# A change to a kernel

A Trainium2 kernel in raw Bass. Each change is traced through the code before it is run; then its result is given, and at the end why.

## The inputs

From the reference program:

~~~python
D_MODEL = 1024
BATCH = 1
SEQ = 256
DEPTH = 1
N_HEADS_ATTN = 8
HEAD_DIM = 64
ATTN_WIDTH = N_HEADS_ATTN * HEAD_DIM
IDX_HEADS = 8
IDX_DIM = 32
TOPK_MAX = 256
Q_BLOCK = 128
CONV_WIDTH = D_MODEL - ATTN_WIDTH
CONV_GROUPS = 8
CONV_K = 3
MIX_WIDTH = ATTN_WIDTH + CONV_WIDTH
ROPE_THETA = 500000.0
ROPE_DIM = HEAD_DIM // 4
D_FF = ((-(-8 * D_MODEL // 3)) + 255) // 256 * 256
DEEPNORM_ALPHA = (2.0 * DEPTH) ** 0.25
DEEPNORM_BETA = (8.0 * DEPTH) ** -0.25
EPS = 1e-5
NEG_INF = -1e30
IN_SPLITS = (ATTN_WIDTH, HEAD_DIM, HEAD_DIM, IDX_HEADS * IDX_DIM, IDX_DIM, IDX_HEADS,
             CONV_WIDTH, CONV_WIDTH, CONV_WIDTH)
IN_COLS = sum(IN_SPLITS)
DEPTH_2 = 2
N_MIXERS = 4
N_PER_MIXER = tuple((DEPTH_2 - m + N_MIXERS - 1) // N_MIXERS for m in range(N_MIXERS))
PLE_DIM = 256
ROPE_THETA_2 = 10000.0
EPS_2 = 1e-6
D_FF_2 = (-((-8 * D_MODEL) // 3) + 255) // 256 * 256
GLA_HEADS = 4
GLA_DK = D_MODEL // 2
GLA_DV = D_MODEL
GLA_HK = GLA_DK // GLA_HEADS
def setup_inputs(seed=0):
    out = dict(first_inputs(seed))
    for name, value in second_inputs(seed + 1).items():
        if name != "x":
            out[name + "_2"] = value
    return out
def setup_inputs(seed=0):
    import zlib
    import numpy as np
    out = dict(_drawn_inputs(seed))
    spreads = {}
    factors = {'ple_norm_2': 5.684,
     'gla_b_gate_f_2': 8.0,
     'gla_b_gate_b_2': 8.0,
     'diff_g_q_2': 3.644,
     'diff_g_k_2': 3.703,
     'diff_lam_q1_2': 2.864,
     'diff_lam_k1_2': 5.567,
     'diff_lam_k2_2': 6.176,
     'diff_g_sub_2': 2.796}
    for name, (base, spread) in spreads.items():
        noise = np.random.default_rng([zlib.crc32(name.encode()), seed]).standard_normal(out[name].shape)
        drawn = base * np.exp(spread * noise) if base else spread * noise
        out[name] = jnp.asarray(drawn.astype(out[name].dtype))
    for name, factor in factors.items():
        out[name] = (out[name] * factor).astype(out[name].dtype)
    return out
~~~

## The kernel

This version passes the check below. Parts that the changes do not touch are left out, as marked.

~~~python
from contextlib import ExitStack
import numpy as np
import concourse.bass as bass
from concourse import mybir
F32 = mybir.dt.float32
F32R = mybir.dt.float32r
ALU = mybir.AluOpType
ACT = mybir.ActivationFunctionType
AX = mybir.AxisListType.X
P = 128
T = 256
D = 1024
KT = D // P
# ... lines 14 to 28 left out
SLAB = 4096
# ... lines 30 to 34 left out
ROWS_B = [("norm_mix_2", 16), ("norm_ffn_2", 16), ("ple_norm_2", 16), ("gla_b_gate_f_2", 4),
# ... lines 36 to 38 left out
    at, n = {}, 0
    for name, k in rows:
        at[name] = n
        n += k
    return at, n
COL_A, NA = column_of(ROWS_A)
COL_B, NB = column_of(ROWS_B)
# ... lines 46 to 48 left out
def shape_constants():
# ... lines 50 to 68 left out
        put("sin_" + tag, sin)
    tri = np.where(p[None, :] <= p[:, None], 0.0, NEG)
    put("causal", np.concatenate([tri, np.zeros((P, P)), tri], 1))
# ... lines 72 to 78 stand in the diff
        self.name, self.n, self.cols, self.tiles, self.dmas = name, n, cols, tiles, dmas
        self.by, self.split, self.loop, self.ahead, self.ring = by, by == "split", loop, ahead, ring
        self.slot = slot
# ... lines 82 to 96 stand in the diff
        Phase("diff_q", 2, SLAB, 4, 1), Phase("diff_k", 2, SLAB, 4, 1), Phase("diff_v", 2, SLAB, 2, 1),
        Phase("out2", 2, SLAB, 4, 1), *ffn(2), *ple(2),
    ]
# ... lines 100 to 102 left out
    slot_dmas, last = [0, 0], [None, None]
    for ph in phases:
        ph.s0, ph.j0, ph.tile0, ph.used0 = len(slabs), used["split"] // 4, tile, used[ph.by]
        if ph.slot is None:
            ph.slot = 1 - slot
        ph.landed, ph.free = [], []
        for _ in range(ph.n):
            used[ph.by] += 4 if ph.split else 1
            tile += ph.tiles
            if ph.ring:
                slot = (ph.slot + _) % 2
                slot_dmas[slot] += ph.dmas if ph.by != "pool" else 0
                ph.landed.append(16 * slot_dmas[slot])
                ph.free.append(last[slot])
                last[slot] = (ph.by, used[ph.by])
                slabs.append(last[slot])
    for n, ph in enumerate(phases):
        ph.next = next((q for q in phases[n + 1:] if q.split), None) if ph.ahead else None
    return phases
PHASES = plan()
PH = {ph.name: ph for ph in PHASES}
class At:
    def __init__(self, i, it=None, b=None):
        self.i, self.it, self.b = i, it, b
        self.parity = i % 2 if it is None else (1 + b) % 2
# ... lines 128 to 132 left out
    def lin(self, base, per):
        return base + self.i * per if self.it is None else self.it * (2 * per) + (base + (1 + self.b) * per)
def rounds(eng, ph, body):
    pairs = (ph.n - 2) // 2 if ph.loop else 0
    if not pairs:
        for i in range(ph.n):
            body(At(i))
        return
    body(At(0))
    with eng.Fori(0, pairs) as it:
        for b in range(2):
            body(At(it * 2 + (1 + b), it, b))
    for i in range(1 + 2 * pairs, ph.n):
        body(At(i))
def wait(eng, sem, value):
    if not isinstance(value, int) or value > 0:
        eng.wait_ge(sem, value)
class Steps:
    def __init__(self, eng, own):
        self.eng, self.own, self.n = eng, own, {}
    def seen(self, sem, k=1):
        self.n[sem.name] = self.n.get(sem.name, 0) + k
    def next(self, sem, k=1):
        self.seen(sem, k)
        self.eng.wait_ge(sem, self.n[sem.name])
    def again(self, sem=None, less=0):
        sem = sem or self.own
        wait(self.eng, sem, self.n.get(sem.name, 0) - less)
    def did(self, ins, sem=None):
        sem = sem or self.own
        self.seen(sem)
        ins.then_inc(sem, 1)
    def link(self, ins, sem=None):
        self.did(ins, sem)
        self.again(sem)
class Banks:
    def __init__(self, pe):
        self.pe, self.n, self.last = pe, {}, {}
    def settle(self, b):
        if b.name in self.last:
            self.pe.wait_ge(*self.last[b.name])
    def claim(self, b, sem):
        self.settle(b)
        self.n[sem.name] = self.n.get(sem.name, 0) + 1
        self.last[b.name] = (sem, self.n[sem.name])
        return self.n[sem.name]
    def skip(self, b, sem, total):
        self.n[sem.name] = max(self.n.get(sem.name, 0), total)
        self.last[b.name] = (sem, total)
def build(nc, a, out, stop=None):
    ctx = ExitStack()
    with ctx:
# ... lines 185 to 189 left out
        def sb(name, words, dt=F32, at=None):
            o = taken[0] if at is None else at
            if at is None:
                taken[0] += (words + 7) // 8 * 8
            assert o + words <= ARENA, (name, o + words)
            place[name] = o
            return nc.alloc_sbuf_tensor_at(name, [P, words], dt, offset=BASE + 4 * o)
# ... lines 197 to 201 left out
        cols_a, cols_b = sb("cols_a", NA), sb("cols_b", NB)
# ... lines 203 to 215 left out
        res = sb("res", KT * T)
        om = sb("om", KT * T)
        ohi, olo = sb("ohi", KT * T, F32R), sb("olo", KT * T, F32R)
        p_hi, p_lo = sb("p_hi", 2 * 2 * T, F32R), sb("p_lo", 2 * 2 * T, F32R)
        mean = sb("mean", T)
        sq_sum = sb("sq_sum", T)
# ... lines 222 to 224 left out
        U = place["acthi"]
        xin, pin = sb("xin", 2048, at=place["work"]), sb("pin", 1024, at=U + 9600)
        rows_a, rows_b, rows_c = (sb(f"rows_{n}", P, at=U + 1024 + P * i) for i, n in enumerate("abc"))
        early = [sb(f"early{i}", SLAB, at=U + 1408 + SLAB * i) for i in range(2)]
# ... lines 229 to 236 left out
        score, kept = sb("score", 384, at=U + 10248), sb("kept", 384, at=U + 10632)
        mix_sq = sb("mix_sq", KT * T, at=U)
        W = place["work"]
# ... lines 240 to 245 stand in the diff
        g_o = sb("g_o", 2048, at=U)
        g_v, g_r = sb("g_v", 2048, at=U + 2048), sb("g_r", 2048, at=U + 4096)
        g_la = [sb(f"g_la{d}", 1024, at=U + 6144 + 1024 * d) for d in range(2)]
        g_b = [sb(f"g_b{d}", 1024, at=U + 8192 + 1024 * d) for d in range(2)]
        g_ke = [sb(f"g_ke{d}", 1024, at=W + 1024 * d) for d in range(2)]
# ... lines 251 to 253 left out
        O = place["om"]
# ... lines 255 to 265 left out
        G = [ctx.enter_context(nc.psum_tensor(f"gemm{i}", [P, 512], F32)) for i in range(4)]
        X = [ctx.enter_context(nc.psum_tensor(f"aux{i}", [P, 512], F32)) for i in range(4)]
        def sem(name):
# ... lines 269 to 275 stand in the diff
        set_zero = sem("set_zero")
        hi_ready, lo_ready = sem("hi_ready"), sem("lo_ready")
# ... lines 278 to 280 left out
        dve_read = sem("dve_read")
# ... lines 282 to 284 left out
        om_ready, ohi_ready, olo_ready = sem("om_ready"), sem("ohi_ready"), sem("olo_ready")
        sq_ready, stat_done, sd_ready = sem("sq_ready"), sem("stat_done"), sem("sd_ready")
        squares_summed = sem("squares_summed")
# ... lines 288 to 319 left out
        def B(name, t=0, n=1):
            return cols_b[:, COL_B[name] + t:COL_B[name] + t + n]
        def tl(buf, t, n=1, w=T):
            if isinstance(t, int):
                return buf[:, t * w:(t + n) * w]
            return buf[:, bass.ds(t * w, n * w)]
        def bc(ap, n):
            w = ap.shape[1]
            return ap.rearrange("p (r n) -> p r n", r=1).to_broadcast([P, n, w])
# ... lines 329 to 339 stand in the diff
            return v[:, :, c0 + i * n:c0 + (i + 1) * n] if isinstance(i, int) else v[:, :, bass.ds(i * n + c0, n)]
        def flat(slot, k, n):
            buf = raw[slot] if isinstance(slot, int) else slot
            return buf[:, 0:k * n].rearrange("p (k n) -> p k n", k=k)
        w_in, ada = a["w_in"][0], a["w_ada"][0]
# ... lines 345 to 347 left out
        def gate_up(wg, cg, wu, cu):
# ... lines 349 to 352 left out
        def down(w):
# ... lines 354 to 368 left out
        sources = {
            **{f"ada{i}": columns(ada, 512 * i) for i in range(12)},
            "in_q": columns(w_in, 0), "in_idx": idx_slab, "in_v": v_slab,
            "in_gc": columns(w_in, C_GC), "in_hc": columns(w_in, C_HC), "in_gb": columns(w_in, C_GB),
            "out0": columns(a["w_out"][0], 0),
            "gate_up0": gate_up(a["w_gate"][0], 0, a["w_up"][0], 0), "down0": down(a["w_down"][0]),
# ... lines 375 to 380 left out
        for k in (1, 2):
            f_in, w_p = a["ffn_w_in_2"][k - 1], a["ple_w_proj_2"][k - 1]
            sources[f"gate_up{k}"] = gate_up(f_in, 0, f_in, F)
            sources[f"down{k}"] = down(a["ffn_w_out_2"][k - 1])
            sources[f"ple_proj{k}"] = lambda i, slot, w_p=w_p: [(flat(slot, 2, D), kmaj(w_p, 0, D))]
            sources[f"ple_gate{k}"] = columns(a["ple_w_gate_2"][k - 1], 0)
        def on(name):
            return stop is None or PH[name].s0 < PH[stop].s0
# ... lines 389 to 395 stand in the diff
            if at.it is not None:
                return ph, At(at.i + 1, at.it, at.b + 1)
# ... lines 398 to 400 left out
        reader_done = {"split": lo_ready, "dve": dve_summed, "pool": pool_summed, "pe": z_done}
        block = ctx.enter_context(nc.Block())
        @block.sync
        def _(sp):
            sp.dma_start(rows_c[0:KT, :], a["c"][0].rearrange("(r n) -> r n", n=P)).then_inc(c_in, 16)
            sp.dma_start(ident, a["shape_constants"][:, 0:P]).then_inc(c_in, 16)
            for ph in PHASES:
                if not on(ph.name):
                    break
                if ph.by == "pool":
                    continue
                if not ph.ring:
# ... lines 413 to 415 left out
                    for dst, src in sources[ph.name](0, early[i]):
                        sp.dma_start(dst, src).then_inc(early_in[i], 16)
# ... lines 418 to 420 left out
                def load(at, ph=ph):
                    slot = (ph.slot + at.parity) % 2
                    if ph.free[0 if at.it is not None else at.i] is not None:
                        by = {f[0] for f in (ph.free[1:] if at.it is not None else [ph.free[at.i]])}
                        assert len(by) == 1
                        done = reader_done[by.pop()]
                        sp.wait_ge(done, at.of([f[1] if f else 0 for f in ph.free]))
                    for dst, src in sources[ph.name](at.i, slot):
                        sp.dma_start(dst, src).then_inc(landed[slot], 16)
# ... lines 430 to 436 left out
        def _(pool):
# ... lines 438 to 441 left out
            def rope_cosines(r):
                src, tiles, cos = ((2, (0, 1), "cos_q"), (4, (2, 3), "cos_q"), (8, (4, 7), None), (8, (5, 6), "cos_i"))[r]
                pool.wait_ge(rope_src, src)
                if r == 0:
                    pool.wait_ge(const_in, 16)
                if cos:
                    me.did(pool.tensor_tensor(v3(tl(rope_out, tiles[0], 2), 2), v3(tl(rope_in, tiles[0], 2), 2),
# ... lines 449 to 452 left out
            if on("in_q"):
                pool.wait_ge(res_in, 4)
                pool.wait_ge(mod_set, 1)
                for t in range(KT):
                    me.did(pool.tensor_scalar(tl(om, t), tl(res, t), mod[:, 8 + t:9 + t], mod[:, t:t + 1],
                                              ALU.mult, ALU.add), om_ready)
# ... lines 459 to 462 left out
            def sum_slab(i):
                ph = PH[f"ada{i}"]
                w = raw[ph.slot]
                me.next(scaled_by_c)
                me.link(pool.tensor_tensor(w[:, 0:2048], w[:, 0:2048], w[:, 2048:4096], ALU.add))
                me.link(pool.tensor_tensor(w[:, 0:1024], w[:, 0:1024], w[:, 1024:2048], ALU.add))
# ... lines 469 to 481 stand in the diff
                    sum_slab(i)
            def ffn(k):
                ph = PH[f"gate_up{k}"]
                n0 = FT * k
                def body(at):
                    for j in range(2):
                        n = at.lin(n0 + j, 2)
                        t = at.lin(j, 2)
                        wait(pool, silu_done, n + 1)
                        wait(pool, up_in, n + 1)
                        wait(pool, actlo_ready, n - 1)
                        pool.tensor_tensor(tl(prod, j), tl(sg, j), tl(ut, j), ALU.mult).then_inc(prod_done, 1)
                        if not (isinstance(t, int) and t == 0):
                            wait(pool, acthi_ready, n)
                            pool.tensor_tensor(tl(actlo, t - 1), tl(prod, 1 - j), tl(acthi, t - 1).bitcast(F32),
                                               ALU.subtract).then_inc(actlo_ready, 1)
                rounds(pool, ph, body)
                wait(pool, acthi_ready, n0 + FT)
                pool.tensor_tensor(tl(actlo, FT - 1), tl(prod, 1), tl(acthi, FT - 1).bitcast(F32),
                                   ALU.subtract).then_inc(actlo_ready, 1)
            SQ_BEFORE = {"gla_z": 4 + 4 + 4, "gate_up1": GH, "gate_up2": 4}
            def skip_squares(name):
                me.seen(sq_ready, SQ_BEFORE[name])
            def sum_squares():
                me.next(sq_ready, 2)
                me.did(pool.tensor_tensor(sq_sum[:, :], tl(sq, 0), tl(sq, 1), ALU.add))
                for t in range(2, KT):
                    me.next(sq_ready)
# ... lines 510 to 515 stand in the diff
                    if t == 0:
                        me.next(pp_ready, KT)
                    if t >= 2:
                        pool.wait_ge(ple_added, KT * (k - 1) + t - 1)
                    me.did(pool.tensor_tensor(tl(prod, t % 2), tl(sg, t % 2), tl(pp, t), ALU.mult), ple_prod)
            def late_tiles(n):
                pool.wait_ge(sd_ready, (5, 6)[n])
                for t in (4, 6):
                    me.did(pool.tensor_tensor(v3(tl(res, t, 2), 2), v3(tl(res, t, 2), 2), bc(rstd[:, 0:T], 2),
                                              ALU.mult), late_scaled)
            if on("gate_up0"):
                late_tiles(0)
                ffn(0)
            if on("gla_z"):
                late_tiles(1)
                skip_squares("gla_z")
                sum_squares()
# ... lines 533 to 545 left out
                    me.did(pool.tensor_tensor(tl(g_r, 2 * h, 2), tl(g_o, 2 * h, 2), tl(g_r, 2 * h, 2), ALU.mult), gated)
            if on("gate_up1"):
                skip_squares("gate_up1")
# ... lines 549 to 555 stand in the diff
            if on("diff_v"):
                for r in range(8):
                    me.next(qk_normed)
# ... lines 559 to 562 left out
                                              ALU.mult), qk_cos)
            if on("gate_up2"):
                skip_squares("gate_up2")
# ... lines 566 to 572 stand in the diff
            me = Steps(act, act_step)
            act.wait_ge(c_ready_t, 1)
            me.did(act.activation(c_act[:, :], X[3][:, 48:56], ACT.Silu), c_ready)
# ... lines 576 to 587 left out
            me.seen(setup_t)
            for n, bank in enumerate((X[0], X[1], X[2], G[1])):
                me.next(setup_t)
                me.did(act.activation(tl(res, n, w=512), bank[:, :], ACT.Copy), res_in)
# ... lines 592 to 595 left out
            def split(ph, at, q):
                slot, w = (ph.slot + at.parity) % 2, ph.cols // 4
                hslot = (ph.j0 + at.parity) % 2
                if q == 0:
                    act.wait_ge(landed[slot], at.of(ph.landed))
                act.activation(whi[hslot][:, q * w:(q + 1) * w], raw[slot][:, q * w:(q + 1) * w],
                               ACT.Copy).then_inc(hi_ready, 1)
            def ahead(ph, at, q):
# ... lines 604 to 606 left out
                if q == 0:
                    wait(act, tile_done, at.lin(ph.tile0, ph.tiles))
                split(*nxt, q)
            def prep(order=range(KT), free=None, squares=False, then=None):
                if free:
                    wait(act, tile_done, free)
                for t in order:
                    me.next(om_ready)
                    me.did(act.activation(tl(ohi, t), tl(om, t), ACT.Copy), ohi_ready)
                    if then:
                        then(t)
                    if squares:
                        me.did(act.activation(tl(sq, t), tl(res, t), ACT.Square), sq_ready)
# ... lines 620 to 647 left out
            def evac(dst_of, sem_, scale_of=None):
                def one(ph, at, t):
                    wait(act, tile_done, at.lin(ph.tile0 + t + 1, ph.tiles))
                    bank, n = bank_of(ph, at, t)
                    kw = {"scale": scale_of(t)} if scale_of else {}
                    me.did(act.activation(dst_of(at, t), bank[:, 0:n], ACT.Copy, **kw), sem_)
                return one
            def gemm(name, one=None, after=None):
                if not on(name):
                    return
                ph = PH[name]
                def body(at):
                    for t in range(ph.tiles):
                        for q in quarters(ph, t):
                            ahead(ph, at, q)
                        if one:
                            one(ph, at, t)
                        if after:
                            after(at, t)
                rounds(act, ph, body)
            def scale_by_c(i):
                ph = PH[f"ada{i}"]
                act.wait_ge(side_in, 16 * (POOL_SLABS.index(i) + 1))
                for k in range(KT):
                    w = raw[ph.slot][:, 512 * k:512 * (k + 1)]
                    ins = act.activation(w, w, ACT.Copy, scale=c_act[:, k:k + 1])
                me.did(ins, scaled_by_c)
# ... lines 675 to 679 left out
            if on("ada4"):
                scale_by_c(4)
# ... lines 682 to 688 left out
            if on("ada6"):
                scale_by_c(5)
            gemm("in_hc")
# ... lines 692 to 702 stand in the diff
                            ap = logit[:, 384 * (i % 2) + c0:384 * (i % 2) + c0 + n]
                            ins = act.activation(ap, ap, ACT.Exp, bias=neg_max[:, 2 * (i % 2) + qt:2 * (i % 2) + qt + 1],
                                                 accum_out=sums[:, 2 * (i % 2) + qt:2 * (i % 2) + qt + 1])
                        me.did(ins, exp_done)
                    if i >= 1:
# ... lines 708 to 710 left out
                        me.did(act.activation(tl(prob_t, (i - 1) % 2, w=384), G[2 + (i - 1) % 2][:, 0:384],
                                              ACT.Copy), pt_ready)
            if on("out0"):
                group_root((0, 1), mixed, mix_sq, 1.0 / HD, 0, X[0:2],
                           lambda: [split(PH["out0"], At(0), q) for q in range(4)])
                prep(order=(0, 1, 2, 3))
            gemm("out0")
            def layer_norm(n, squares):
                for t in range(0, KT, 2):
                    me.next(centered)
                    me.did(act.activation(tl(sq, t, 2), tl(res, t, 2), ACT.Square), sq_ready)
                root(X[1], T, 1.0 / D, 0, rstd[:, 0:T])
                g, b = (fold[:, 16:24], fold[:, 24:32]) if n == 0 else (A("ln2_g", 0, 8), A("ln2_b", 0, 8))
                prep(free=PH["out0" if n == 0 else "down0"].tile0 + 8)
                for t in range(KT + 1):
                    if t < KT:
                        me.did(act.activation(tl(res, t), tl(res, t), ACT.Identity, bias=b[:, t:t + 1],
                                              scale=g[:, t:t + 1]), res_ready)
                    if squares and t:
                        me.again(res_ready, less=int(t < KT))
                        me.did(act.activation(tl(sq, t - 1), tl(res, t - 1), ACT.Square), sq_ready)
            def ffn(k):
                if not on(f"gate_up{k}"):
                    return
                n0 = FT * k
                def high(n, t, j):
                    wait(act, prod_done, n + 1)
                    act.activation(tl(acthi, t), tl(prod, j), ACT.Copy).then_inc(acthi_ready, 1)
                def after(at, t):
                    if t % 2 == 0:
                        return
                    j = t // 2
                    n, m = at.lin(n0 + j, 2), at.lin(j, 2)
                    wait(act, gate_in, n + 1)
                    wait(act, prod_done, n - 1)
                    act.activation(tl(sg, j), tl(gt, j), ACT.Silu).then_inc(silu_done, 1)
                    if not (isinstance(m, int) and m == 0):
# ... lines 748 to 754 stand in the diff
            if on("gla_z"):
                layer_norm(1, True)
# ... lines 757 to 770 left out
            ph = PH["gla_v"]
# ... lines 772 to 784 left out
            if on("out1"):
# ... lines 786 to 788 left out
                for h in range(GH):
                    me.next(kt_done)
                    me.did(act.activation(kd_tok[:, :], G[1][:, :], ACT.Copy), kt_ready)
                for h in range(GH):
                    act.wait_ge(go_read, GH)
                    me.did(act.activation(tl(g_sq, 2 * h, 2), tl(g_o, 2 * h, 2), ACT.Square), sq_ready)
                roots([(G[n], g_rs[:, 512 * n:512 * n + 512]) for n in range(2)], 1.0 / GDV, 1)
                prep(free=PH["gla_r"].tile0 + 8)
            gemm("out1")
            def rms(free, full):
                prep(free=free, squares=True)
                root(X[0], T + 2 if full else T, 1.0 / D, 1, rstd[:, 0:T + 2 if full else T])
# ... lines 801 to 807 stand in the diff
                    n = KT * (k - 1) + 4 * at.i + t
                    act.wait_ge(ple_in, n + 1)
                    wait(act, ple_prod, n - 1)
                    act.activation(tl(sg, t % 2), tl(gt, t % 2), ACT.Sigmoid).then_inc(ple_sig, 1)
                gemm(f"ple_gate{k}", after=after)
            if on("gate_up1"):
                rms(PH["out1"].tile0 + 8, False)
            ffn(1)
            ple(1)
            if on("diff_q"):
                rms(PH["ple_gate1"].tile0 + 8, True)
            for base, name in ((0, "diff_q"), (4, "diff_k")):
                def after(at, t, base=base):
                    buf = d_q if base == 0 else d_k
                    if t % 2 == 1:
# ... lines 823 to 826 left out
                        me.did(act.activation(tl(d_sq, r % 2, w=512), tl(buf, 2 * (r - base), 2), ACT.Square), qk_sq)
# ... lines 828 to 832 left out
                gemm(name, after=after)
# ... lines 834 to 861 left out
        def _(dve):
            me = Steps(dve, dve_step)
            def low(ph, at, q):
                slot, w = (ph.slot + at.parity) % 2, ph.cols // 4
                hslot = (ph.j0 + at.parity) % 2
                dve.wait_ge(hi_ready, at.lin(4 * ph.j0 + q + 1, 4))
                dve.tensor_tensor(wlo[hslot][:, q * w:(q + 1) * w], raw[slot][:, q * w:(q + 1) * w],
                                  whi[hslot][:, q * w:(q + 1) * w].bitcast(F32), ALU.subtract).then_inc(lo_ready, 1)
            def gemm(name, one=None, after=None):
                if not on(name):
                    return
                ph = PH[name]
                def body(at):
                    for t in range(ph.tiles):
                        nxt = follow(ph, at)
                        if nxt is not None and on(nxt[0].name):
                            for q in quarters(ph, t):
                                low(*nxt, q)
                        if one:
                            wait(dve, tile_done, at.lin(ph.tile0 + t + 1, ph.tiles))
                            one(at, t, bank_of(ph, at, t)[0])
                        if after:
                            after(at, t)
                rounds(dve, ph, body)
            def prep(make, order=range(KT), free=None):
                if free:
                    wait(dve, tile_done, free)
                def rest(t):
                    me.next(ohi_ready)
                    me.did(dve.tensor_tensor(tl(olo, t), tl(om, t), tl(ohi, t).bitcast(F32), ALU.subtract), olo_ready)
                last = None
                for t in order:
                    me.did(make(t), om_ready)
                    if last is not None:
                        rest(last)
                    last = t
                rest(last)
            def modulate(i):
                ph = PH[f"ada{i}"]
                if ph.ring:
                    src, came = raw[ph.slot], (landed[ph.slot], ph.landed[0])
                else:
                    src, came = early[i - 2], (early_in[i - 2], 16)
                acc = tl(macc, mod_half(i), w=512)
                dve.wait_ge(*came)
                wait(dve, mod_done, half_free(i))
# ... lines 908 to 927 left out
            if on("in_q"):
                for q in range(4):
                    low(PH["in_q"], At(0), q)
                for t in range(KT):
                    dve.wait_ge(om_ready, t + 1)
# ... lines 933 to 995 left out
            def short_conv(at, t, bank):
                u = upad[:, (T + 2) * t:(T + 2) * (t + 1)]
                me.next(gc_ready)
                me.link(dve.tensor_tensor(u[:, 2:T + 2], bank[:, 0:T], tl(gc, t), ALU.mult), dve_read)
                me.link(dve.tensor_scalar(tl(conv, t), u[:, 0:T], A("conv_w", t), None, ALU.mult))
                for j in (1, 2):
                    me.link(dve.scalar_tensor_tensor(tl(conv, t), u[:, j:j + T], A("conv_w", 4 * j + t), tl(conv, t),
                                                     ALU.mult, ALU.add))
            gemm("in_hc", short_conv)
            if on("in_gb"):
                me.again(idx_acc)
                me.link(dve.tensor_tensor(kept[:, :], score[:, :], C("causal", 384), ALU.add))
# ... lines 1008 to 1016 left out
                me.did(dve.tensor_tensor(allow[:, :], allow[:, :], C("causal", 384), ALU.add))
# ... lines 1018 to 1020 left out
            def group_make(src, buf, gain):
                def make(t):
                    if t % 2 == 0:
# ... lines 1024 to 1030 stand in the diff
                me.again()
                for i in range(NH + 2):
                    if i < NH:
# ... lines 1034 to 1037 left out
                        me.link(dve.scalar_tensor_tensor(lg, G[i % 2][:, 0:384], HD ** -0.5, allow[:, :],
                                                         ALU.mult, ALU.add), score_read)
# ... lines 1040 to 1043 left out
                    if i in MOD_STEPS:
                        modulate(MOD_STEPS[i])
# ... lines 1046 to 1057 left out
                me.link(dve.tensor_tensor(mod[:, 16:48], X[3][:, 16:48], A("b_ada", 16, 32), ALU.add), mod_read)
                me.link(dve.tensor_scalar(mod[:, 32:40], mod[:, 32:40], 1.0, None, ALU.add))
                me.did(dve.tensor_tensor(fold[:, 0:8], A("ln1_g", 0, 8), mod[:, 32:40], ALU.mult))
                me.link(dve.tensor_tensor(fold[:, 8:16], A("ln1_b", 0, 8), mod[:, 32:40], ALU.mult))
                me.did(dve.tensor_tensor(fold[:, 8:16], fold[:, 8:16], mod[:, 24:32], ALU.add))
                me.did(dve.tensor_scalar(fold[:, 16:24], A("ln1_g", 0, 8), ALPHA, None, ALU.mult))
                me.did(dve.tensor_scalar(fold[:, 24:32], A("ln1_b", 0, 8), ALPHA, None, ALU.mult))
                me.did(dve.tensor_tensor(fold[:, 32:40], A("ln2_g", 0, 8), B("norm_mix_2", 0, 8), ALU.mult))
                me.link(dve.tensor_tensor(fold[:, 40:48], A("ln2_b", 0, 8), B("norm_mix_2", 0, 8), ALU.mult))
            if on("out0"):
                for q in range(4):
                    low(PH["out0"], At(0), q)
                me.again(mixed_ready)
                prep(mix_make, order=(0, 1, 2, 3))
            def residual(gate=None):
                def one(at, t, bank):
                    m = at.lin(t, PH_tiles[0])
                    if gate is None:
                        ins = dve.tensor_tensor(tl(res, m), bank[:, 0:T], tl(res, m), ALU.add)
                    else:
                        g = mod[:, gate + m:gate + m + 1] if isinstance(m, int) else mod[:, bass.ds(m + gate, 1)]
                        ins = dve.scalar_tensor_tensor(tl(res, m), bank[:, 0:T], g, tl(res, m), ALU.mult, ALU.add)
# ... lines 1080 to 1088 stand in the diff
            def layer_norm(n):
                me.again(dve_read)
                me.next(mean_done)
                me.link(dve.tensor_scalar(mean[:, :], X[0][:, 0:T], 1.0 / D, None, ALU.mult), mean_ready)
                for t in range(0, KT, 2):
                    me.did(dve.tensor_tensor(v3(tl(res, t, 2), 2), v3(tl(res, t, 2), 2), bc(mean[:, :], 2),
                                             ALU.subtract), centered)
                me.next(sd_ready)
                me.again(centered)
                def scaled_tiles(t):
                    if t in (0, 2):
                        me.link(dve.tensor_tensor(v3(tl(res, t, 2), 2), v3(tl(res, t, 2), 2), bc(rstd[:, 0:T], 2),
                                                  ALU.mult))
                    elif t in (4, 6):
                        me.next(late_scaled)
                g, b = (fold[:, 0:8], fold[:, 8:16]) if n == 0 else (fold[:, 32:40], fold[:, 40:48])
                def make(t):
                    scaled_tiles(t)
                    return dve.tensor_scalar(tl(om, t), tl(res, t), g[:, t:t + 1], b[:, t:t + 1], ALU.mult, ALU.add)
                prep(make, free=PH["out0" if n == 0 else "down0"].tile0 + 8)
            def root():
                me.next(sd_ready)
            def rms(gain, free):
                me.again(dve_read)
                me.again(ple_added)
                prep(lambda t: dve.tensor_scalar(tl(om, t), tl(res, t), gain(t), None, ALU.mult), free=free)
            def ffn(k):
                if not on(f"gate_up{k}"):
                    return
                n0 = FT * k
                def one(at, t, bank):
                    j = t // 2
                    n = at.lin(n0 + j, 2)
                    wait(dve, silu_done if t % 2 == 0 else prod_done, n - 1)
                    dst = tl(gt if t % 2 == 0 else ut, j)
                    if k == 0:
                        ins = dve.tensor_copy(dst, bank[:, 0:T])
                    else:
                        ins = dve.tensor_tensor(dst, bank[:, 0:T], rstd[:, 0:T], ALU.mult)
                    ins.then_inc(gate_in if t % 2 == 0 else up_in, 1)
# ... lines 1129 to 1139 stand in the diff
                    me.next(ple_prod)
                    me.did(dve.tensor_tensor(tl(res, t), tl(res, t), tl(prod, t % 2), ALU.add), ple_added)
                def one(at, t, bank):
                    m = 4 * at.i + t
                    wait(dve, ple_sig, KT * (k - 1) + m - 1)
                    me.did(dve.tensor_tensor(tl(gt, t % 2), bank[:, 0:T], rstd[:, 0:T], ALU.mult), ple_in)
                    if m:
                        add(m - 1)
                gemm(f"ple_gate{k}", one)
                add(KT - 1)
            if on("gate_up0"):
                layer_norm(0)
            ffn(0)
# ... lines 1153 to 1168 left out
            gemm("gla_q", scaled(g_q, dve_read, GDK ** -0.5))
# ... lines 1170 to 1267 left out
            for base, name in ((0, "diff_q"), (4, "diff_k")):
                def after(at, t, base=base):
# ... lines 1270 to 1320 left out
        def _(pe):
# ... lines 1322 to 1332 left out
            def gemm(name, freed, shape="plain", olo_from=None, order=range(KT), after=None, before=None):
# ... lines 1334 to 1337 left out
                def body(at):
# ... lines 1339 to 1342 left out
                    pe.wait_ge(lo_ready, at.lin(4 * (ph.j0 + 1), 4))
                    first = isinstance(at.i, int) and at.i == 0
                    for t in range(ph.tiles):
                        bank, n = bank_of(ph, at, t)
                        if shape == "gate_up":
                            by = gate_in if t % 2 == 0 else up_in
                            if first:
                                banks.claim(bank, by)
                            else:
                                wait(pe, by, at.lin(FT * int(name[-1]) + t // 2 - 1, 2))
                        elif shape == "down":
                            if first:
                                banks.claim(bank, freed)
                            else:
                                if at.i is not None and at.it is None and at.i == 1 or at.it is not None and at.b == 0:
                                    banks.settle(G[1]) if at.it is not None else None
                                wait(pe, freed, at.lin(base - 1, 1))
# ... lines 1360 to 1369 left out
                        for n_, k in enumerate(ks):
                            if first and t == 0 and olo_from is not None:
                                pe.wait_ge(olo_ready, olo_from + n_ + 1)
# ... lines 1373 to 1377 left out
                            else:
                                src = {"down": (acthi, actlo), "ple": (p_hi, p_lo)}.get(shape, (ohi, olo))
# ... lines 1380 to 1416 left out
            def modulation(i):
                ph = PH[f"ada{i}"]
                pe.wait_ge(pool_summed if i in POOL_SLABS else dve_summed, ph.used0 + 1)
# ... lines 1420 to 1486 left out
                              stop=True).then_inc(idx_done, 1)
            gemm("in_hc", dve_read)
# ... lines 1489 to 1495 stand in the diff
                    rows = slice(HD * (i % 2), HD * (i % 2) + HD)
                    q, kk = tl(rope_out, i // 2), tl(rope_out, 4)
# ... lines 1498 to 1501 left out
                for i in range(NH + 2):
                    if i + 1 < NH:
                        scores(i + 1)
                    for n in MOD_TAKEN.get(i, ()):
# ... lines 1506 to 1527 left out
            def mean_sums(tiles):
                for t in tiles:
                    if t == 0:
                        banks.claim(X[0], mean_ready)
                    pe.wait_ge(dve_read, STREAM[0] + t + 1)
# ... lines 1533 to 1547 left out
            gemm("out0", dve_read, olo_from=8, order=(4, 5, 6, 7, 0, 1, 2, 3),
                 after=lambda at, t: mean_sums([4 * at.i + t - 1]) if 4 * at.i + t else None)
            def ffn(k, stat):
                if not on(f"gate_up{k}"):
                    return
                def after(at, t):
                    if stat and t == 0 and at.it is None and at.i == 0:
                        stats()
                gemm(f"gate_up{k}", gate_in, shape="gate_up", olo_from=next_operand(), after=after)
                STREAM[0] = banks.n[dve_read.name]
                def before(at):
                    if k == 0 and at.it is None and at.i == KT - 1:
                        mean_sums(range(KT - 2))
                gemm(f"down{k}", dve_read, shape="down", before=before,
                     after=lambda at, t: mean_sums([KT - 2]) if k == 0 and at.it is None and at.i == KT - 1 else None)
# ... lines 1563 to 1572 left out
            if on("gla_z"):
# ... lines 1574 to 1579 left out
                for k in range(KT):
                    pe.wait_ge(olo_ready, start + k + 1)
# ... lines 1582 to 1671 left out
            def partners(r):
                banks.claim(X[2 + r % 2], qk_rot_read)
                pe.wait_ge(qk_normed, r + 1)
                src = tl(d_q, 2 * r, 2) if r < 4 else tl(d_k, 2 * r - 8, 2)
                pe.matmul(X[2 + r % 2][:, :], C("rot_d"), src, start=True, stop=True).then_inc(qk_rot, 1)
            start = next_operand() if on("diff_q") else 0
            for base, name in ((0, "diff_q"), (4, "diff_k")):
                def after(at, t, base=base):
# ... lines 1680 to 1755 left out
~~~

## The check

Each version is built for the chip and then run in the instruction-level simulator with its race detector on. The run must end, and the outputs must be finite and agree with the reference within bounds. A version can fail by a data race, a semaphore race, a deadlock, NaN or inf, wrong values, a read of memory that it has not written, or a refusal by the build. The simulator fills memory that was never written with NaN and refuses most reads of bytes that still belong to an earlier tile.

## Change 1, to the kernel above

~~~diff
--- before.py
+++ after.py
@@ -72,7 +72,7 @@
     same = p[:, None] // CH == p[None, :] // CH
     put("gla_mask", np.concatenate([same & (p[:, None] <= p[None, :]), same & (p[:, None] > p[None, :])], 1) * 1.0)
     return out
-POOL_SLABS = (4, 5, 6, 7)
+POOL_SLABS = (4, 5, 6, 7, 11)
 class Phase:
     def __init__(self, name, n, cols, tiles, dmas, by="split", loop=False, ahead=True, ring=True,
                  slot=None):
@@ -82,15 +82,15 @@
 def plan():
     ffn = lambda k: [Phase(f"gate_up{k}", FT // 2, SLAB, 4, 2, loop=True), Phase(f"down{k}", KT, F, 1, 2, loop=True)]
     ple = lambda k: [Phase(f"ple_proj{k}", 1, 2048, 8, 1), Phase(f"ple_gate{k}", 2, SLAB, 4, 1)]
-    ada = lambda i: Phase(f"ada{i}", 1, SLAB, 0, 1, by="pool" if i in POOL_SLABS else "dve", ahead=False,
-                          ring=i not in (2, 3), slot=0 if i in (0, 8, 9, 11) else 1)
+    ada = lambda i: Phase(f"ada{i}", 1, SLAB, 0, 1, by="pool" if i in POOL_SLABS else "dve",
+                          ahead=False, ring=i not in (2, 3), slot=0 if i in (0, 8, 9, 11) else 1)
     phases = [
         ada(0), ada(1), ada(2), ada(3),
         Phase("in_q", 1, SLAB, 4, 1, slot=0), Phase("in_idx", 1, SLAB, 4, 7, slot=1),
         Phase("in_v", 1, 8 * 72, 2, 2, slot=0), ada(4), Phase("in_gc", 1, SLAB, 4, 1, slot=0), ada(5),
         Phase("in_hc", 1, SLAB, 4, 1, slot=0), ada(6), Phase("in_gb", 1, SLAB, 4, 1, ahead=False, slot=0), ada(7),
-        *[ada(i) for i in range(8, 12)],
-        Phase("out0", 2, SLAB, 4, 1), *ffn(0),
+        ada(8), ada(9), ada(10), ada(11),
+        Phase("out0", 2, SLAB, 4, 1, slot=1), *ffn(0),
         Phase("gla_z", 1, 8 * 3 * RANK, 0, 2, by="pe"), Phase("gla_q", 1, SLAB, 4, 1),
         Phase("gla_k", 1, SLAB, 4, 1), Phase("gla_v", 2, SLAB, 2, 1), Phase("gla_r", 2, SLAB, 4, 1),
         Phase("out1", 2, SLAB, 4, 1), *ffn(1), *ple(1),
@@ -240,6 +240,7 @@
         allow = sb("allow", 384, at=W)
         logit = sb("logit", 2 * 384, at=W + 384)
         prob_t = sb("prob_t", 2 * 384, at=W + 1152)
+        dsq = sb("dsq", 2 * T, at=W)
         gt, sg = sb("gt", 2 * T, at=W), sb("sg", 2 * T, at=W + 512)
         ut, prod = sb("ut", 2 * T, at=W + 1024), sb("prod", 2 * T, at=W + 1536)
         g_q, g_k = sb("g_q", 1024, at=U), sb("g_k", 1024, at=U + 1024)
@@ -269,7 +270,7 @@
             return ctx.enter_context(nc.semaphore(name))
         landed = [sem("landed0"), sem("landed1")]
         side_in = sem("side_in")
-        late_scaled = sem("late_scaled")
+        late_scaled, sq_added = sem("late_scaled"), sem("sq_added")
         res_in, mod_set = sem("res_in"), sem("mod_set")
         c_in, early_in = sem("c_in"), [sem("early_in0"), sem("early_in1")]
         params_in, gates_in, const_in, x_in = sem("params_in"), sem("gates_in"), sem("const_in"), sem("x_in")
@@ -329,11 +330,11 @@
         def v3(ap, n):
             return ap.rearrange("p (r n) -> p r n", r=n)
         ident = C("ident")
-        MOD_STEPS, MOD_TAKEN = {0: 8, 2: 9, 4: 10, 5: 11}, {0: (6,), 1: (8,), 3: (9, 7), 5: (10,), 6: (11,)}
+        MOD_STEPS, MOD_TAKEN = {0: 8, 2: 9, 4: 10}, {0: (6,), 1: (8,), 3: (9, 7), 5: (10,), 8: (11,)}
         MOD_ORDER = (0, 1, 2, 3, 4, 5, 6, 8, 9, 7, 10, 11)
         mod_half = lambda i: i % 2 if i < 4 else int(i in POOL_SLABS)
         def half_free(i):
-            before = [j for j in range(i) if mod_half(j) == mod_half(i)]
+            before = [j for j in range(i) if j in MOD_ORDER and mod_half(j) == mod_half(i)]
             return MOD_ORDER.index(before[-1]) + 1 if before else 0
         def kmaj(w, c0, n, i=0):
             v = w.rearrange("(k p) n -> p k n", p=P)
@@ -389,7 +390,9 @@
         def bank_of(ph, at, t):
             if ph.tiles == 2:
                 return (G[t], 72) if ph.name == "in_v" else (G[2 * at.parity + t], 512)
-            return G[{1: at.parity, 4: t, 8: t % 4}[ph.tiles]], T
+            if ph.tiles == 8:
+                return (G + X[1:])[t % 7], T
+            return G[at.parity if ph.tiles == 1 else t], T
         def quarters(ph, t):
             return {1: (0, 1, 2, 3), 2: (2 * t, 2 * t + 1), 4: (t,), 8: () if t % 2 else (t // 2,)}[ph.tiles]
         def follow(ph, at):
@@ -469,13 +472,16 @@
                 wait(pool, mod_done, half_free(i))
                 pool.wait_ge(olo_ready, KT)
                 me.did(pool.tensor_tensor(tl(macc, mod_half(i), w=512), w[:, 0:512], w[:, 512:1024], ALU.add), pool_summed)
+            def load_slab(i):
+                ph = PH[f"ada{i}"]
+                by, count = ph.free[0]
+                pool.wait_ge(reader_done[by], count)
+                for dst, src in sources[ph.name](0, ph.slot):
+                    pool.dma_start(dst, src).then_inc(side_in, 16)
             for i in POOL_SLABS:
                 ph = PH[f"ada{i}"]
                 if on(ph.name):
-                    by, count = ph.free[0]
-                    pool.wait_ge(reader_done[by], count)
-                    for dst, src in sources[ph.name](0, ph.slot):
-                        pool.dma_start(dst, src).then_inc(side_in, 16)
+                    load_slab(i)
                     if i in POOL_ROPES:
                         for r in POOL_ROPES[i]:
                             rope_cosines(r)
@@ -510,6 +516,22 @@
                     me.again()
                     ins = pool.tensor_tensor(sq_sum[:, :], sq_sum[:, :], tl(sq, t), ALU.add)
                     me.did(ins) if t < KT - 1 else me.did(ins, squares_summed)
+            def sum_squares_early(k):
+                n, a0 = me.n.get(sq_ready.name, 0), me.n.get(sq_added.name, 0)
+                def body(at):
+                    pool.wait_ge(sq_ready, at.lin(n + 1, 1))
+                    wait(pool, sq_added, at.lin(a0, 1))
+                    src = tl(dsq, at.parity)
+                    if isinstance(at.i, int) and at.i == 0:
+                        pool.tensor_copy(sq_sum[:, :], src).then_inc(sq_added, 1)
+                    else:
+                        last = isinstance(at.i, int) and at.i == KT - 1
+                        pool.tensor_tensor(sq_sum[:, :], sq_sum[:, :], src, ALU.add).then_inc(
+                            squares_summed if last else sq_added, 1)
+                rounds(pool, PH[f"down{k}"], body)
+                me.seen(sq_ready, KT)
+                me.seen(sq_added, KT - 1)
+                me.seen(squares_summed)
             def ple(k):
                 for t in range(KT):
                     me.next(ple_sig)
@@ -549,7 +571,7 @@
                 sum_squares()
                 ffn(1)
             if on("ple_proj1"):
-                sum_squares()
+                sum_squares_early(1)
                 ple(1)
             if on("diff_q"):
                 sum_squares()
@@ -566,7 +588,7 @@
                 sum_squares()
                 ffn(2)
             if on("ple_proj2"):
-                sum_squares()
+                sum_squares_early(2)
                 ple(2)
         @block.scalar
         def _(act):
@@ -692,11 +714,13 @@
             if on("ada6"):
                 scale_by_c(6)
             gemm("in_gb")
-            if on("ada11"):
+            if on("ada10"):
                 group_root((2, 3), mixed, mix_sq, 1.0 / HD, 0, X[0:2])
                 prep(order=(4, 5, 6, 7), free=PH["in_gb"].tile0 + 4)
                 scale_by_c(7)
                 for i in range(NH + 1):
+                    if i == 4:
+                        scale_by_c(11)
                     if i < NH:
                         me.next(max_ready)
                         for qt, (c0, n) in enumerate(((0, P), (P, 2 * P))):
@@ -748,7 +772,16 @@
                         high(n - 1, m - 1, 1 - j)
                 gemm(f"gate_up{k}", after=after)
                 high(n0 + FT - 1, FT - 1, 1)
-                gemm(f"down{k}")
+                o, a0 = me.n.get(om_ready.name, 0), (KT - 1) * (k - 1)
+                def early(at, t):
+                    wait(act, om_ready, at.lin(o + 1, 1))
+                    act.activation(tl(ohi, at.i), tl(om, at.i), ACT.Copy).then_inc(ohi_ready, 1)
+                    wait(act, sq_added, at.lin(a0 - 1, 1))
+                    act.activation(tl(dsq, at.parity), tl(res, at.i), ACT.Square).then_inc(sq_ready, 1)
+                gemm(f"down{k}", after=early if k and on(f"ple_proj{k}") else None)
+                if k:
+                    for sem_ in (om_ready, ohi_ready, sq_ready):
+                        me.seen(sem_, KT)
             if on("gate_up0"):
                 layer_norm(0, False)
             ffn(0)
@@ -801,7 +834,6 @@
             def ple(k):
                 if not on(f"ple_proj{k}"):
                     return
-                prep(free=PH[f"gate_up{k}"].tile0 + 4 * PH[f"gate_up{k}"].n, squares=True)
                 gemm(f"ple_proj{k}", evac(lambda at, t: tl(pp, t), pp_ready))
                 root(X[0], T, 1.0 / D, 1, rstd[:, 0:T])
                 def after(at, t):
@@ -1024,7 +1056,7 @@
                         me.next(sd_ready)
                     return dve.scalar_tensor_tensor(tl(om, t), tl(src, t), gain(t), tl(buf, t), ALU.mult, ALU.mult)
                 return make
-            if on("ada11"):
+            if on("ada10"):
                 mix_make = group_make(mixed, mix_sq, lambda t: A("attn_norm_g", t) if t < 4 else A("conv_norm_g", t - 4))
                 me.again(mixed_ready)
                 prep(mix_make, order=(4, 5, 6, 7), free=PH["in_gb"].tile0 + 4)
@@ -1080,9 +1112,9 @@
                     ins.then_inc(dve_read, 1)
                 return one
             PH_tiles = [4]
-            def add_to_residual(name, gate=None):
+            def add_to_residual(name, gate=None, after=None):
                 PH_tiles[0] = PH[name].tiles
-                gemm(name, residual(gate))
+                gemm(name, residual(gate), after)
                 if on(name):
                     me.seen(dve_read, PH[name].tiles * PH[name].n)
             add_to_residual("out0", 16)
@@ -1129,11 +1161,22 @@
                 gemm(f"gate_up{k}", one)
                 if k == 0:
                     dve.wait_ge(res_ready, KT)
-                add_to_residual(f"down{k}", 40 if k == 0 else None)
+                d, h = me.n.get(dve_read.name, 0), me.n.get(ohi_ready.name, 0)
+                def early(at, t):
+                    m = at.i
+                    c = COL_B["ple_norm_2"] + KT * (k - 1)
+                    gain = cols_b[:, c + m:c + m + 1] if isinstance(m, int) else cols_b[:, bass.ds(m + c, 1)]
+                    dve.wait_ge(dve_read, at.lin(d + 1, 1))
+                    dve.tensor_scalar(tl(om, m), tl(res, m), gain, None, ALU.mult).then_inc(om_ready, 1)
+                    dve.wait_ge(ohi_ready, at.lin(h + 1, 1))
+                    dve.tensor_tensor(tl(olo, m), tl(om, m), tl(ohi, m).bitcast(F32), ALU.subtract).then_inc(olo_ready, 1)
+                add_to_residual(f"down{k}", 40 if k == 0 else None, early if k and on(f"ple_proj{k}") else None)
+                if k:
+                    for sem_ in (om_ready, ohi_ready, olo_ready):
+                        me.seen(sem_, KT)
             def ple(k):
                 if not on(f"ple_proj{k}"):
                     return
-                rms(lambda t: B("ple_norm_2", KT * (k - 1) + t), PH[f"gate_up{k}"].tile0 + 4 * PH[f"gate_up{k}"].n)
                 gemm(f"ple_proj{k}")
                 root()
                 def add(t):
@@ -1489,7 +1532,7 @@
             if on("ada6"):
                 modulation(5)
             gemm("in_gb", mixed_ready)
-            if on("ada11"):
+            if on("ada10"):
                 group_stats((2, 3), C("blk"), mix_sq, X[0:2])
                 def scores(i):
                     banks.claim(G[i % 2], score_read)
~~~

### Trace

1. Hunks in order.
- `POOL_SLABS` gains 11; this touches `side_in`, `pool_summed` and macc half 1.
- `ada` is reflowed, and `out0` is given `slot=1`.
- `dsq`, 2*T = 512 words at W, aliases `gt`.
- A new semaphore `sq_added`.
- `MOD_STEPS` loses 11. `MOD_TAKEN` moves 11 from step 6 to step 8. `half_free` filters by `MOD_ORDER`.
- `bank_of`: the 8-tile phases rotate over G0..G3, X1..X3.
- Pool: `load_slab` is factored out; `sum_squares_early` replaces `sum_squares` for both ple phases.
- ACT: `scale_by_c(11)` at i == 4; `early` inside down1 and down2; the `prep` in `ple` goes.
- DVE: `early` inside down1 and down2; the `rms` in `ple` goes.
- Guards change from `ada11` to `ada10`.

2. Plan numbers. The dve uses are ada0..3 (1..4), ada8 = 5, ada9 = 6, ada10 = 7. The pool uses are ada4..7 = 1..4 and ada11 = 5. Slot 0 holds ada8, ada9, ada11; slot 1 holds ada7, ada10. So ada11 has free = ("dve", 6), ada10 has ("pool", 4), out0[0] in slot 1 has ("dve", 7), and out0[1] in slot 0 has ("pool", 5). The automatic slot for out0 would be 1 - 0 = 1 too. `slot_dmas` skips pool loads, so `landed[0]` does not expect the ada11 transfer. SP skips the phase by `if ph.by == "pool": continue`.

3. Can the ada11 chain lock up? Pool, after `sum_slab(7)`, waits dve_summed >= 6, which is DVE step 2 (`modulate(9)`). That needs mod_done >= half_free(9) = index(8)+1 = 8, which PE supplies at step 1. Pool's DMA then raises `side_in` to 80, and ACT at i == 4 waits 16*(4+1) = 80. `sum_slab(11)` waits half_free(11): the last half-1 slab below 11 is 7, at index 9, so 10. PE meets that at step 3 with (9, 7). PE takes 11 at step 8 with pool_summed >= used0+1 = 5.

4. The converse: does DVE step 2 depend on ACT i = 4? The `range(NH + 2)` loop runs behind its own index, so step 2 can need only earlier exps. For ada10, DVE step 4 needs pool_summed 4, mod_done 9 and the SP load. `sum_slab(7)` needs mod_done index(6)+1 = 7, from PE step 0, and `scale_by_c(7)` precedes the loop. No cycle. The PE loop reaches 9, so key 8 is executed, and `MOD_ORDER` still ends 10, 11.

5. Could macc half 1 be overwritten before PE reads slab 7? Slab 11's final add waits mod_done 10, which counts slab 7's matmuls. For half 0: 8 waits 3, 9 waits 8, 10 waits 9. Where macc sits is left out; its later life lasts until PE step 8, and DVE's mod add and the preparation of out0's operand tiles 0 to 3 come after the attention loop.

6. Down loop trips. `down` has n = 8 and loop=True: At(0), three pairs for 1..6, At(7). DVE at trip i: `low` of the next slab, the residual on tile_done, then `dve.wait_ge(dve_read, d+1+i)`. The value d is read before `add_to_residual` counts anything, and the gate_up evacuations increment `gate_in` and `up_in` only, so d is right. Then om(i) is written, ohi_ready >= h+1+i is awaited, and olo(i) is written. ACT waits om_ready >= o+1+i, writes ohi(i), and squares res(i). Its read of res(i) is covered because DVE emits om only after waiting on the residual's completion.

7. The removed `free` waits protected ohi and olo against PE's gate_up reads. Trip 0 on DVE runs after tile_done of down tile 0, and the Trainium skill's TensorE page says matmuls complete in program order, so every gate_up read has ended. ACT inherits this through om_ready. The down matmuls read `acthi, actlo`, not ohi and olo. Closed.

8. `sq_added` counts, k = 1 (a0 = 0). Pool trip i waits i: trip 0 none, trip 1 waits 1, trip 6 waits 6, trip 7 waits 7 and then increments `squares_summed`. That makes 7 increments. For k = 2, Pool's a0 = 7 from `me.seen(sq_added, KT - 1)`, and ACT's (KT-1)*(k-1) = 7 agrees. ACT writes dsq[i%2] after a0+i-1: trip 2 waits 1, meaning Pool has read trip 0; trip 7 waits 6, meaning trip 5 was read. The first loop trip gives 2*it + 0, a harmless wait for 0 at it = 0. These waits also cover the skill's warning that same-engine waits are often required, for sq_sum as well.

9. Is `dsq` over `gt` safe on both sides? At entry, the last Silu reading gt precedes prod_done n0+FT, which ACT's final `high` waits on. At exit, DVE writes gt in `ple_gate` after `root()`, that is sd_ready, behind stat_done, behind squares_summed, behind Pool's last dsq read. ACT's `sg` starts at W+512, exactly past dsq. sq_sum itself is first rewritten after ACT's square, and ACT had already passed the gate_up root whose statistics PE read from sq_sum.

10. Counter bookkeeping. The old path gave om, ohi, olo and sq +8 each; the new one adds them by `me.seen(sem_, KT)` on ACT and DVE, and Pool sees sq_ready +8 and squares_summed +1. So `SQ_BEFORE["gate_up2"] = 4` still fits. `early` exists only for k nonzero, as does the `seen`. DVE's gain column COL_B + 8*(k-1) + m equals B("ple_norm_2", ...). Its dynamic form `bass.ds(m + c, 1)` matches the scalar pointer form in `residual`.

11. Deadlock inside down? ACT at i splits slab i+1 before `early`, and DVE does `low` of i+1 before waiting for tile i, so PE is not starved. ACT early(i) needs DVE om(i), and DVE olo(i) needs ACT ohi(i), each earlier in the other's order. Pool reaches `sum_squares_early` after its ffn tail, which needs only acthi_ready. No cycle.

12. Banks in ple_proj: tiles 0..3 on G0..G3, 4..6 on X1..X3, 7 on G0. `stats` and `root` use X[0], which is excluded. ACT is the only reader, each after its tile_done. Reuse of G0 at tile 7 and the next users of these banks go through `claim`, whose `settle` waits the recorded reader. Whether the gemm's 8-tile branch and every earlier user of X1..X3 register a claim stands in left-out lines (1360 to 1369 among them); the printed `partners` and `mean_sums` do claim. Nothing printed shows an unregistered use. Each tile is 256 fp32 within a 2 KiB bank.

13. Operand legality: Pool touches dsq and sq_sum in SBUF only, ACT writes ohi as F32R as `prep` did, and res is guarded by dve_read after the residual.

14. Weighing: no counter, alias or cycle was found broken. The riskiest new access is ACT's square into `dsq`, closed by `wait(act, sq_added, at.lin(a0 - 1, 1))` and at exit by sd_ready. The residual risk is the X1..X3 bank history in unseen lines, which would appear as a race. The forecast is that the version passes.

Verdict before the run: it passes the check (chance of passing: 81 in 100).

### Result

The version passed the check.

## Why change 1 passed

A near version deadlocked:

~~~text
DeadlockException: Deadlock detected!
simulate(): machine quiescent with 12 timeline(s) still parked — deadlock:
  Core 0: ACT waits for PE, PE waits for PL, PL waits for ACT.
  The program has branches, so an instruction said to be still to come may never run.
  Core 0: ACT is stuck at I-2148 (Activation, kernel.py:641): stat_done (Sem136) is 10 and must be >= 11. PE I-8807 (Matmult, kernel.py:1446) would add 1, but PE is stuck at it; 7 more instructions would add to it.
[cut]
~~~

From that version to this one:

~~~diff
--- before.py
+++ after.py
@@ -526,8 +526,11 @@
                         pool.tensor_copy(sq_sum[:, :], src).then_inc(sq_added, 1)
                     else:
-                        pool.tensor_tensor(sq_sum[:, :], sq_sum[:, :], src, ALU.add).then_inc(sq_added, 1)
+                        last = isinstance(at.i, int) and at.i == KT - 1
+                        pool.tensor_tensor(sq_sum[:, :], sq_sum[:, :], src, ALU.add).then_inc(
+                            squares_summed if last else sq_added, 1)
                 rounds(pool, PH[f"down{k}"], body)
                 me.seen(sq_ready, KT)
-                me.seen(sq_added, KT)
+                me.seen(sq_added, KT - 1)
+                me.seen(squares_summed)
             def ple(k):
                 for t in range(KT):
@@ -770,5 +773,5 @@
                 gemm(f"gate_up{k}", after=after)
                 high(n0 + FT - 1, FT - 1, 1)
-                o, a0 = me.n.get(om_ready.name, 0), KT * (k - 1)
+                o, a0 = me.n.get(om_ready.name, 0), (KT - 1) * (k - 1)
                 def early(at, t):
                     wait(act, om_ready, at.lin(o + 1, 1))
~~~

The easiest break is the handoff at the end of `down1` and `down2`. The removed `sum_squares` ended with `me.did(ins, squares_summed)`, the signal that the full sum of squares is ready. Its replacement keeps this with `squares_summed if last else sq_added`. The last trip, `At(7)`, has an integer index, so `last` is true there. The other seven trips raise `sq_added`, which matches `KT - 1` in Pool's ledger and `(KT - 1) * (k - 1)` on ACT (0, then 7).

The near version raised `sq_added` on all eight trips, with `KT` in both ledgers, and never raised `squares_summed` there. Its message has ACT waiting for `stat_done` at 11 with 10 present, PE stuck at I-8807, and Pool waiting for ACT. Likely reading: PE's statistics wait for `squares_summed`, ACT sits in `root` ahead of the sigmoids, and Pool in `ple` waits `ple_sig`. The message does not name the semaphore at PE, and PE's wait stands in left-out lines.

The deciding rule comes from the code: a replacement for a producer must raise the signal its consumer still counts. The message shows the cycle that follows without it.

The trace in hindsight. The decisive step is 8, which counts seven `sq_added` increments and then the one on `squares_summed`. Step 9 carries that signal on to `stat_done` and `sd_ready`, and step 10 books it on Pool. Step 11 calls the down loop free of cycles without walking PE's statistics wait, the one that parked in the near version; step 9 covers that chain only as an ordering argument. Step 12 rested on left-out lines for the claims of X[1..3], and steps 5 and 9 relied on an unprinted `macc` place and PE's unprinted statistics code. The pass settles in the simulator the bank history and `macc` lifetime doubts; chip behaviour is not run.

To carry over. When a reduction is moved into an earlier loop, check that its last trip still raises the semaphore the consumer waits on, and that every engine's ledger counts only the remaining increments of the new semaphore.
